# A change to a kernel

A Trainium2 kernel in raw Bass. Each change is traced through the code before it is run; then its result is given, and at the end why.

## The inputs

From the reference program:

~~~python
D_MODEL = 1024
BATCH = 1
SEQ = 512
DEPTH = 1
CHUNK = 64
Q_BLOCK = 128
HEAD_DIM = 64
N_HEADS_SB = 8
N_HEADS_FOX = 8
D_SB = N_HEADS_SB * HEAD_DIM
D_FOX = N_HEADS_FOX * HEAD_DIM
N_BRANCH = 2
IN_SIZES = (D_SB, D_SB, D_SB, D_SB,
            D_FOX, D_FOX, D_FOX, D_FOX,
            N_HEADS_FOX,
            N_BRANCH * D_MODEL)
D_IN = sum(IN_SIZES)
EPS = 1e-6
NEG_BIG = -1e30
N_MEM = 256
MIX_WIDTH = D_MODEL
DA_WIDTH = MIX_WIDTH // 2
CV_WIDTH = MIX_WIDTH - DA_WIDTH
DA_HEADS = 4
DA_VDIM = DA_WIDTH // DA_HEADS
DA_QKDIM = DA_VDIM // 2
ROT_DIM = DA_QKDIM // 4
ROPE_THETA = 500000.0
CV_KERNEL = 31
X_HEADS = 4
X_HEAD_DIM = D_MODEL // X_HEADS
D_FF = 2816
FFN_KERNEL = 3
Q_COLS = DA_HEADS * 2 * DA_QKDIM
K_COLS = DA_HEADS * 2 * DA_QKDIM
V_COLS = DA_HEADS * DA_VDIM
CV_COLS = 2 * CV_WIDTH
IN_COLS = Q_COLS + K_COLS + V_COLS + CV_COLS
_drawn_inputs = setup_inputs
def setup_inputs(seed=0):
    out = dict(first_inputs(seed))
    for name, value in second_inputs(seed + 1).items():
        if name != "x":
            out[name + "_2"] = value
    return out
def setup_inputs(seed=0):
    import zlib
    import numpy as np
    out = dict(_drawn_inputs(seed))
    spreads = {}
    factors = {'norm_g': 5.564,
     'b_gate': 8.0,
     'norm_mix_g_2': 3.1,
     'lam_q1_2': 8.0,
     'lam_k1_2': 2.839,
     'subln_g_2': 5.929,
     'cv_dw_b_2': 3.525,
     'cv_ln_g_2': 6.006,
     'cv_ln_b_2': 6.723,
     'norm_cross_g_2': 8.0,
     'norm_mem_g_2': 8.0,
     'norm_ffn_g_2': 3.988,
     'norm_final_g_2': 2.855}
    for name, (base, spread) in spreads.items():
        noise = np.random.default_rng([zlib.crc32(name.encode()), seed]).standard_normal(out[name].shape)
        drawn = base * np.exp(spread * noise) if base else spread * noise
        out[name] = __import__('jax').numpy.asarray(drawn.astype(out[name].dtype))
    for name, factor in factors.items():
        out[name] = (out[name] * factor).astype(out[name].dtype)
    return out
~~~

## The kernel

This version passes the check below. Parts that the changes do not touch are left out, as marked.

~~~python
from contextlib import ExitStack
import numpy as np
import concourse.bass as bass
from concourse import mybir
F32 = mybir.dt.float32
F32R = mybir.dt.float32r
BF16 = mybir.dt.bfloat16
I32 = mybir.dt.int32
ALU = mybir.AluOpType
ACT = mybir.ActivationFunctionType
AX_X = mybir.AxisListType.X
P = 128
T = 512
D = 1024
KC = 8
M = 256
EPS = 1e-6
NEG = -1e30
LAM_INIT = 0.2
U = 1024
PARAMS = [("norm_g", 8), ("b_ada", 24), ("b_gate", 16), ("norm_mix_g_2", 8), ("norm_cross_g_2", 8),
          ("norm_mem_g_2", 8), ("norm_ffn_g_2", 8), ("norm_final_g_2", 8), ("final_g", 8), ("subln_g_2", 1),
          ("cv_dw_b_2", 4), ("cv_ln_g_2", 4), ("cv_ln_b_2", 4), ("c", 8), ("cv_dw_w_2", 124),
          ("ffn_dw_w_2", 132), ("b_forget", 1)]
POFF = {}
_o = 0
for _n, _w in PARAMS:
# ... lines 28 to 35 stand in the diff
    c = {
        "ident": np.eye(128),
        "tri8": np.where(i[:, None] >= i[None, :], -8.0, 0.0),
        "m8": np.full((128, 128), -8.0),
        "o1024": np.full((128, 128), 2.0 ** -10),
        "o128": np.full((128, 128), 2.0 ** -7),
        "o512": np.full((128, 128), 2.0 ** -9),
# ... lines 43 to 54 stand in the diff
        out[:, o:o + 128] = c[name]
    o = N_R * 128
    for h in range(8):
        out[h, o + h] = 1.0
# ... lines 59 to 65 stand in the diff
def masks():
    row, i = np.arange(128)[:, None], np.arange(128)[None, :]
    return np.concatenate([row == i, np.where(row >= i, NEG, 0.0), np.where(i > row, NEG, 0.0)], axis=1).astype(np.float32)
class Signal:
    def __init__(self, name, step=1):
        self.name, self.step, self.sem, self.n, self.value, self.counting = name, step, None, 0, {}, True
    def up(self, *key):
        self.n += self.step
        if self.counting:
            assert key not in self.value, (self.name, key)
            self.value[key] = self.n
        else:
            assert self.value[key] == self.n, (self.name, key)
        return self.sem, self.step
    def at(self, key):
        return self.value[key]
class Nothing:
    def then_inc(self, sem, n):
        return self
class Engine:
    def __init__(self, e=None):
        self.e, self.passed, self.none = e, {}, Nothing()
    def wait_ge(self, signal, *key):
        if self.e is None:
            return
        n = signal.at(key)
        if self.passed.get(signal.name, 0) < n:
            self.passed[signal.name] = n
            self.e.wait_ge(signal.sem, n)
    def mm(self, out, lhs, rhs, start, stop, skip=False):
        return self.none if self.e is None else self.e.matmul(out, lhs, rhs, start=start, stop=stop,
                                                              skip_group_check=skip)
    def turn(self, out, in_, ident):
        return self.none if self.e is None else self.e.transpose(out, in_, ident)
    def fn(self, out, in_, func, **kw):
        return self.none if self.e is None else self.e.activation(out, in_, func, **kw)
    def tt(self, out, a, b, op):
        return self.none if self.e is None else self.e.tensor_tensor(out, a, b, op)
# ... lines 104 to 115 left out
    def zero(self, out):
        return self.none if self.e is None else self.e.memset(out, 0.0)
    def dma(self, out, in_):
        return self.none if self.e is None else self.e.dma_start(out, in_)
def f32(ap):
    return ap.bitcast(F32)
D_STEP = {0: (1, 3), 1: (1, 4), 2: (2, 0), 3: (2, 1), 4: (2, 3), 5: (2, 4), 6: (3, 0), 7: (3, 1), 8: (3, 3), 9: (3, 4)}
# ... lines 123 to 133 left out
def unit_order():
# ... lines 135 to 149 left out
    u += [("dq", 0), ("cw", 2, 0), ("dk", 0), ("cw", 2, 1), ("dq", 1)]
    done = CW_BEFORE
    for n in range(16):
        step = D_STEP.get(n, (0, 0))
        more = [("cw", 2 + x // 8, x // 2 % 4) for x in range(done, done + CW_HALVES[n]) if x % 2]
        done += CW_HALVES[n]
        u += [(("dq", "dk")[step[1] // 3], step[0])] if step[1] in (1, 4) else []
# ... lines 157 to 163 left out
    for g, (n0, n1) in enumerate(((0, 9), (9, 17), (17, 22))):
# ... lines 165 to 168 left out
PLACE = {u: j for j, u in enumerate(UNITS)}
# ... lines 170 to 175 left out
C2 = float(np.float32(np.round((2 * np.pi - C1) * 2 ** 20) / 2 ** 20))
C3 = float(2 * np.pi - C1 - C2)
MAGIC = 12582912.0
CO = N_R * 128
def build(nc, args):
# ... lines 181 to 184 left out
    def at(name, shape, dt, offset=None):
        nb = int(np.prod(shape[1:])) * (2 if dt == BF16 else 4)
        if offset is None:
            offset = off[0]
            off[0] += (nb + 31) // 32 * 32
        assert offset + nb <= 229344, (name, offset + nb)
        return nc.alloc_sbuf_tensor_at(name, list(shape), dt, offset=offset)
# ... lines 192 to 201 left out
    TM = [at(f"tm{i}", [P, T], F32) for i in range(7)]
# ... lines 203 to 213 left out
    GE = [at(f"ge{i}", [P, T], F32, sq0 + o) for i, o in enumerate((0, 4096, 6144))]
# ... lines 215 to 254 left out
    ADA = [at(f"ada{j}", [P, U], F32, o) for j, o in enumerate(o_ada)]
# ... lines 256 to 259 left out
    STb = at("stb", [P, T], F32)
# ... lines 261 to 267 left out
    CPAl = at("cpal", [P, 2, T + 30], F32R)
    o_ac, o_yc = (ac0, ac0 + 2048, cp1, cp1 + 2176), (cp0, cp0 + 2176, cp2, cp2 + 2176)
    AC = [at(f"ac{j}", [P, T], F32, o_ac[j]) for j in range(4)]
    LM = at("lm", [P, 384], F32, cp0 + 6912)
    v20 = off[0]
    V2h = at("v2h", [P, 4, T], F32R)
    V2l = at("v2l", [P, 4, T], F32R)
    dq0 = off[0]
    DQh, DQl, DKh, DKl = ([None] * 2 for _ in range(4))
    for i in range(2):
        DQh[i], DQl[i] = at(f"dqh{i}", [P, T], F32R), at(f"dql{i}", [P, T], F32R)
        DKh[i], DKl[i] = at(f"dkh{i}", [P, T], F32R), at(f"dkl{i}", [P, T], F32R)
    yf0 = off[0]
    YF = at("yf", [P, 4, T], F32)
# ... lines 282 to 289 stand in the diff
    YCl = [at(f"ycl{j}", [P, T], F32R, o_ac[j]) for j in range(4)]
    off[0] = b2
    Oh = at("oh", [P, KC, T], F32R)
    CPh = at("cph", [P, 2, T], F32R)
    Ol = at("ol", [P, KC, T], F32R, dq0)
    KV = at("kv", [P, KC, T], F32, v20)
    off[0] = yf0
    CVh = [at(f"cvh{i}", [P, 2, M], F32R) for i in range(2)]
    CVl = [at(f"cvl{i}", [P, 2, M], F32R) for i in range(2)]
    CKh = [at(f"ckh{i}", [P, 2, M], F32R) for i in range(2)]
    CKl = [at(f"ckl{i}", [P, 2, M], F32R) for i in range(2)]
    CPl = at("cpl", [P, 2, T], F32R)
    off[0] = b2
    NZ = 10
# ... lines 304 to 306 left out
    PS = [nc.alloc_psum_tensor(f"ps{i}", [P, T], F32) for i in range(8)]
    signals = []
    def sig(name, step=1):
        signals.append(Signal(name, step))
        return signals[-1]
    l_raw = [sig(f"l_raw{i}", 16) for i in range(RING)]
    l_par, l_x, l_xb, l_cont, l_con, l_msk, l_x2, l_mem, l_pos, l_lam, l_out = (
        sig(n, 16) for n in ("l_par", "l_x", "l_xb", "l_cont", "l_con", "l_msk", "l_x2", "l_mem", "l_pos", "l_lam", "l_out"))
    l_gate = [sig(f"l_gate{i}", 16) for i in range(2)]
    l_kept = [sig(f"l_kept{i}", 16) for i in range(3)]
    l_mout, l_min, l_kv = ([sig(f"{n}{i}", 16) for i in range(2)] for n in ("l_mout", "l_min", "l_kv"))
    l_back = [sig(f"l_back{i}", 16) for i in range(6)]
    l_ada = [*l_back, *l_gate, *l_kept, *l_mout, *l_min, l_kv[0]]
    s_wh, s_wl, s_unit = sig("s_wh"), sig("s_wl"), sig("s_unit")
    s_sq, s_sqhd, s_sqld, s_sum = sig("s_sq"), sig("s_sqhd"), sig("s_sqld"), sig("s_sum")
    s_add, s_root, s_sqrt, s_spread = sig("s_add"), sig("s_root"), sig("s_sqrt"), sig("s_spread")
    s_conr, s_mk, s_mod, s_ada, s_modp, s_modc, s_gain = (
        sig(n) for n in ("s_conr", "s_mk", "s_mod", "s_ada", "s_modp", "s_modc", "s_gain"))
    s_ht, s_hh, s_hl = sig("s_ht"), sig("s_hh"), sig("s_hl")
    s_vh, s_vl, s_qh, s_ql, s_kh, s_kl, s_sz = (
        sig(n) for n in ("s_vh", "s_vl", "s_qh", "s_ql", "s_kh", "s_kl", "s_sz"))
    s_z, s_relu, s_abs, s_exp, s_ln, s_sp, s_sph, s_spl = (
        sig(n) for n in ("s_z", "s_relu", "s_abs", "s_exp", "s_ln", "s_sp", "s_sph", "s_spl"))
    s_cum, s_ew, s_ewh, s_ewl, s_pv, s_gy, s_yh, s_yl = (
        sig(n) for n in ("s_cum", "s_ew", "s_ewh", "s_ewl", "s_pv", "s_gy", "s_yh", "s_yl"))
    s_fz, s_fd, s_fa, s_fp = sig("s_fz"), sig("s_fd"), sig("s_fa"), sig("s_fp")
    s_max, s_bias, s_pe, s_rc, s_pn, s_dn = (
        sig(n) for n in ("s_max", "s_bias", "s_pe", "s_rc", "s_pn", "s_dn"))
    s_turn, s_pth, s_ptl = sig("s_turn"), sig("s_pth"), sig("s_ptl")
    s_gl, s_sg, s_gp, s_gs, s_mh, s_ml, s_x = (
        sig(n) for n in ("s_gl", "s_sg", "s_gp", "s_gs", "s_mh", "s_ml", "s_x"))
# ... lines 338 to 345 stand in the diff
    s_ckh, s_ckl, s_cvh, s_cvl, s_cqx, s_cqh, s_cql, s_cn, s_oh, s_ol = (
        sig(n) for n in ("s_ckh", "s_ckl", "s_cvh", "s_cvl", "s_cqx", "s_cqh", "s_cql", "s_cn", "s_oh", "s_ol"))
    s_cbz, s_cb, s_c0, s_c1, s_c2, s_silu, s_zz, s_zh, s_zl, s_xf = (
        sig(n) for n in ("s_cbz", "s_cb", "s_c0", "s_c1", "s_c2", "s_silu", "s_zz", "s_zh", "s_zl", "s_xf"))
    def con_f(name, w=128):
        o = (CONSTS.index(name) - N_R) * 128 + 16
        return con_raw[:, o:o + w]
    def con_r(name):
        o = CONSTS.index(name) * 128
        return conr[:, o:o + 128]
    def pcol(name, j=0, rows=P):
        return par_sb[0:rows, POFF[name] + j:POFF[name] + j + 1]
    def prow(name, n, j=0):
        return par_sb[:, POFF[name] + j:POFF[name] + j + n]
    def blocks(ap, m):
        return ap.rearrange("p (m j) -> p m j", m=m)
    def ident(m):
        return con_f("ident").unsqueeze(1).to_broadcast([P, m, 128])
# ... lines 364 to 366 left out
    def tensor_program(pe):
        bank = [None] * 8
# ... lines 369 to 372 left out
        def chunks(name, b, ks, first, last, xh, xl, hs, ls, n=T):
# ... lines 374 to 385 left out
            if last:
                end.then_inc(*s_unit.up(name))
# ... lines 388 to 390 left out
        def hhalf(gen, name, part, b):
            half(name, part, b, lambda k: HH[:, k, :], lambda k: HL[:, k, :],
                 lambda k: (s_hh, gen, k), lambda k: (s_hl, gen, k))
# ... lines 394 to 398 left out
        def hproj(gen, name, b):
            hhalf(gen, name, 0, b)
            hhalf(gen, name, 1, b)
        def sums(key, b, ones, p, hs, ls, first, last, n=T):
            pe.wait_ge(hs, *key)
            pe.mm(PS[b][:, 0:n], con_r(ones), SQh[p][:, 0:n], first, False)
            pe.wait_ge(ls, *key)
            pe.mm(PS[b][:, 0:n], con_r(ones), SQl[p][:, 0:n], False, last).then_inc(*s_sum.up(*key))
        def columns(key, b, t, first=True, end=True):
            for n in range(4):
                last = pe.mm(PS[b][:, n:n + 1], t[:, 128 * n:128 * n + 128], con_f("one", 1), first and n == 0, end,
                             skip=True)
            last.then_inc(*s_sum.up(*key))
        def spread(norm, b, cols=None, of=None, m=4):
# ... lines 413 to 415 left out
            for n in range(m):
                last = pe.mm(PS[b][:, 128 * n:128 * n + 128], cols[:, n:n + 1].to_broadcast([P, 128]), con_f("ident"),
# ... lines 418 to 421 left out
        def mod_end(part, b, ma):
            take(b)
            pe.wait_ge(s_mod, part, 7)
            for f in range(8):
                last = pe.mm(PS[b][:, f:f + 1], ma[:, f * 128:(f + 1) * 128], con_f("one", 1), True, True)
            last.then_inc(*s_modp.up(part))
            bank[b] = (s_modc, (part,))
        def ada_sums(a, b, ma):
            pe.wait_ge(s_mod, a, 6)
            for f in range(4):
                pe.mm(PS[b][:, f:f + 1], ma[:, f * 128:(f + 1) * 128], con_f("one", 1), f == 0, False, skip=True)
# ... lines 433 to 438 left out
            for f in range(4, 8):
                last = pe.mm(PS[b][:, f:f + 1], ma[:, f * 128:(f + 1) * 128], con_f("one", 1), False, True, skip=True)
# ... lines 441 to 447 left out
        bank[7] = (s_sqrt, ("x",))
        spread("x", 7)
        bank[7] = (s_ht, ("1", 7))
# ... lines 451 to 456 left out
        def vproj(br, nm, gen, between=None):
            for u in range(4):
                if between:
                    between(u)
                s = PLACE[nm, u] % RING
                for t in v_rows(br):
                    if u == 0:
                        take(2 + t)
                    pe.wait_ge(s_wh, (nm, u))
                    for kk in range(2):
# ... lines 467 to 471 left out
                        pe.wait_ge(s_wl, (nm, u))
# ... lines 473 to 477 left out
                last.then_inc(*s_unit.up((nm, u)))
            for t in range(4):
                bank[2 + t] = (s_vl, (br, t))
        def qkz(br, c, what, part):
            b = qkz_bank(br, c, what)
            hhalf("1", (br + what, c), part, b)
            if part:
                bank[b] = (s_sz, (br, c)) if what == "z" else ({"q": s_ql, "k": s_kl}[what], (br, c, 1))
        def gate(n, part):
            b = 1 - n % 2
            hhalf("1", gate_unit(n), part, b)
# ... lines 489 to 519 left out
        def cum_a(h):
            for i in (3, 2, 1, 0):
                b, n = 2 + i, T - 128 * i
                take(b)
                for j in range(3, i - 1, -1):
                    nj = T - 128 * j
                    o, w = PS[b][:, 128 * (j - i):n], con_r("tri8" if i == j else "m8")
# ... lines 527 to 547 left out
        def forget(u):
            if u == 0:
                hhalf("1", ("f", 0), 0, 1)
                hhalf("1", ("f", 0), 1, 1)
# ... lines 552 to 556 left out
            if u == 3:
                pe.wait_ge(s_fd, "turned")
                for n in range(4):
                    for b in range(n + 1):
                        last = pe.mm(PS[1][0:8, 128 * n:128 * n + 128], TM[0][:, 8 * b:8 * b + 8],
                                     con_f("triu" if b == n else "one"), b == 0, b == n)
# ... lines 563 to 568 left out
        pe.mm(PS[6][:, 0:M], con_r("o1024"), MPh[:, :], True, False)
        pe.wait_ge(s_sqld, "mem")
        pe.mm(PS[6][:, 0:M], con_r("o1024"), MPl[:, :], False, True).then_inc(*s_sum.up("mem"))
        bank[6] = (s_root, ("mem", "mult"))
# ... lines 573 to 577 left out
        bank[6] = (s_root, ("mem", "out"))
# ... lines 579 to 604 left out
        def turn(b, nj, t, *key):
            take(b)
            for j in range(nj):
                last = pe.turn(PS[b][:, 128 * j:128 * j + 128], t[:, 128 * j:128 * j + 128], con_f("ident"))
# ... lines 609 to 644 left out
        def oproj(name, br, b0, yh, yl):
# ... lines 646 to 657 left out
            last.then_inc(*s_unit.up(name))
# ... lines 659 to 667 left out
        def lead_in(nm, f, b, ks, first, xh, xl, hs, ls):
            chunks((nm, f), b, ks, first, False, xh, xl, hs, ls)
        def out_proj(nm, gen, banks, xh, xl, hs, ls, following, lead=0, end=None, both=False):
            def add(f):
                if not both:
                    sums((gen, f), 7, "o1024", f - 6, s_sqhd, s_sqld, f == 6, f == 7)
                    return
                for x, g in enumerate((gen, gen + "2")):
# ... lines 676 to 680 left out
            for f in range(KC):
                b = banks[f % len(banks)]
                if f < lead:
                    chunks((nm, f), b, end, False, True, xh, xl, hs, ls)
                else:
                    half((nm, f), 0, b, xh, xl, hs, ls)
                    half((nm, f), 1, b, xh, xl, hs, ls)
# ... lines 688 to 699 left out
        bank[6] = (s_root, ("m2", "col"))
        hproj("m", ("u", 4), 1)
        spread("m", 7, sm[:, 64:68], "m2")
        bank[7] = (s_root, ("m", "out"))
        for j in range(4):
            b0, b1 = ((0, 1), (2, 3), (4, 5), (0, 1))[j]
            if j:
                hproj("m", ("u", j), b0)
            bank[b0] = (s_ux, (j, 0))
            if j == 1:
                spread("m2", 6, ncol("m"), "m")
                bank[6] = (s_root, ("m2", "out"))
            if j:
                hproj("m", ("u", 4 + j), b1)
            bank[b1] = (s_ux, (j, 1))
# ... lines 715 to 728 stand in the diff
                if q == 0:
                    take(1)
                    pe.wait_ge(s_pad, 2)
                    pe.wait_ge(s_cpl, j)
                pe.wait_ge(s_wh, ("cw", j, q))
            for x in TAPS[q][4 * part:4 * part + 4]:
                w = slice(128 * (x % 8), 128 * (x % 8) + 128)
                pe.mm(PS[1][:, :], WH[s][:, w], CPAh[:, j - 2, x:x + T], x == 0, False)
                pe.mm(PS[1][:, :], WH[s][:, w], CPAl[:, j - 2, x:x + T], False, False)
                pe.wait_ge(s_wl, ("cw", j, q))
                last = pe.mm(PS[1][:, :], WL[s][:, w], CPAh[:, j - 2, x:x + T], False, x == 30)
            if part == 1:
                last.then_inc(*s_unit.up(("cw", j, q)))
                if q == 3:
                    bank[1] = (s_ac, (j,))
        def qk_d(n):
            h, i = n // 4, n % 4
            p, m = h % 2, 128 * (i + 1)
            pe.wait_ge(s_dl, "dq", h)
            pe.wait_ge(s_dl, "dk", h)
# ... lines 749 to 751 left out
            for x, (q, k) in enumerate(((DQh, DKh), (DQh, DKl), (DQl, DKh))):
# ... lines 753 to 761 left out
        def pv_d(s):
# ... lines 763 to 774 left out
            bank[7] = (s_yf, (s,))
        def ln_mean():
            take(0)
            sums(("ln",), 0, "o512", 0, s_sqhd, s_sqld, True, True)
# ... lines 779 to 784 left out
        def kv(p, x):
# ... lines 786 to 808 left out
            last.then_inc(*s_unit.up(name))
# ... lines 810 to 816 left out
        def sub_out(h):
            spread(("sub", h), 7)
            bank[7] = (s_sub, (h,))
        def wo2(f, ks, first):
            lead_in("wo2", f, 2 + f, ks, first, *yd)
        yd = (lambda k: YDh[:, k, :] if k < 4 else YCh[k - 4][:, :], lambda k: YDl[:, k, :] if k < 4 else YCl[k - 4][:, :],
              lambda k: (s_ydh, k) if k < 4 else (s_ych, k - 4), lambda k: (s_ydl, k) if k < 4 else (s_ycl, k - 4))
        def conv(x):
            cw(2 + x // 8, x // 2 % 4, x % 2)
        def filler(n):
            for x in range(cw_done(n), cw_done(n + 1)):
                conv(x)
            if n >= KV_STEP:
                kv(n - KV_STEP, 0)
# ... lines 831 to 848 stand in the diff
                if n < KV_STEP:
                    filler(n)
                if n == KV_STEP:
                    conv(15)
                if KV_STEP < n < 14:
                    qk_d(n + 2)
                if n:
                    pv_d(n // 2 - 1)
                if n <= KV_STEP:
                    qk_d(n + 2)
                if step is not None:
                    dproj(h, step)
                if n > KV_STEP:
                    kv(n - KV_STEP, 0)
            else:
                if step is not None:
                    dproj(h, step)
                if n < 14:
                    qk_d(n + 2)
                if n in (5, 9, 13):
                    sub_sum(n // 4 - 1)
# ... lines 870 to 880 stand in the diff
                kv(n - KV_STEP, 1)
            if n == 11:
                ln_mean()
            if n == 15:
                ln_square()
        for p in range(16 - KV_STEP, 8):
            kv(p, 0)
            kv(p, 1)
            if p == 6:
                spread("lv", 0)
                bank[0] = (s_lny, (3,))
                pv_d(7)
        sub_sum(3)
        for f in range(3):
# ... lines 895 to 900 left out
        bank[0] = (s_cqx, (0,))
# ... lines 902 to 907 left out
        bank[7] = (s_root, ("c", "out"))
# ... lines 909 to 964 left out
        def up(f, b):
            hproj("f", ("up", f), b)
            bank[b] = (s_cb, (f,))
# ... lines 968 to 985 left out
        bank[0] = (s_cb, (0,))
# ... lines 987 to 989 left out
        bank[7] = (s_root, ("f", "out"))
        for g, (n0, n1) in enumerate(((0, 9), (9, 17), (17, 22))):
# ... lines 992 to 995 left out
        bank[7] = (s_sqrt, ("o",))
# ... lines 997 to 1042 left out
    def scalar_program(act):
        def hi(name):
            j = PLACE[name]
            if j >= N_ADA + RING:
                act.wait_ge(s_unit, UNITS[j - RING])
# ... lines 1048 to 1050 left out
            act.fn(WH[j % RING][:, :], RAW[j % RING][:, :], ACT.Copy).then_inc(*s_wh.up(name))
# ... lines 1052 to 1081 left out
        def vproj(br, nm, dh):
            for u in range(4):
                if u == 3:
                    for t in v_rows(br):
# ... lines 1086 to 1089 left out
                        else:
                            act.wait_ge(s_unit, (nm, 3))
                        if br == "d":
                            act.wait_ge(s_root, "m2", "cols")
                            act.fn(dh[:, t, :], PS[2 + t][:, :], ACT.Copy,
                                   scale=sm[:, 64 + t:65 + t]).then_inc(*s_vh.up(br, t))
                        else:
                            act.fn(dh[:, t, :], PS[2 + t][:, :], ACT.Copy).then_inc(*s_vh.up(br, t))
                if nm != "av" or u >= 2:
                    refill((nm, u))
        def qk_high(br, c, what, heads=(0, 1)):
            p = c % 2
            act.wait_ge(s_unit, (br + what, c))
# ... lines 1103 to 1105 left out
            for x in heads:
                own, other = HALVES[x]
                if what == "k":
                    act.fn(K2[p][x][own, :], b[own, :], ACT.Copy).then_inc(*s_kh.up(br, c, x))
                else:
                    act.fn(Q2[p][x][own, :], b[own, :], ACT.Copy)
                    act.fn(Q2[p][x][other, :], b[own, :], ACT.Copy).then_inc(*s_qh.up(br, c, x))
            if 1 in heads:
                refill((br + what, c))
        def z_gate(br, c):
            act.wait_ge(s_unit, (br + "z", c))
# ... lines 1117 to 1122 left out
        def gate(n):
            act.wait_ge(s_unit, gate_unit(n))
# ... lines 1125 to 1163 left out
        for h in range(8):
# ... lines 1165 to 1175 left out
            if h < 4:
                act.wait_ge(s_mx, 2 * h + 1)
                act.fn(MEMh[:, 2 * h:2 * h + 2, :], MEMT[:, 2 * h:2 * h + 2, :], ACT.Copy).then_inc(*s_mxh.up(h))
# ... lines 1179 to 1186 left out
        def qk_b(h):
# ... lines 1188 to 1196 left out
            for i in (3, 2, 1, 0):
                n, k = 128 * (i + 1), 4 * h + 3 - i
                act.wait_ge(s_rc, "b", h, i)
                act.fn(TM[3 - i][:, 0:n], TM[3 - i][:, 0:n], ACT.Copy, scale=scol(k, 3)).then_inc(*s_pn.up("b", h, i))
        def turn_b(h):
            for i in (3, 2, 1, 0):
# ... lines 1203 to 1207 left out
                act.fn(PTh[:, 0:i + 1, 128 * i:128 * i + 128],
                       PS[2 + i][:, 0:128 * (i + 1)].rearrange("p (j t) -> p j t", j=i + 1),
                       ACT.Copy).then_inc(*s_pth.up("b", h, i))
# ... lines 1211 to 1228 left out
        def residual(gen, f, gain, t, before):
            act.wait_ge(s_x, gen, f)
            act.wait_ge(s_unit, before)
            act.fn(HH[:, f, :], X[:, f, :], ACT.Copy, scale=gain).then_inc(*s_hh.up(gen, f))
# ... lines 1233 to 1237 left out
        for f in range(KC):
# ... lines 1239 to 1244 left out
            if f == 3:
                act.wait_ge(s_tab, 7)
                act.fn(CT[:, :], STb[:, :], ACT.Abs).then_inc(*s_taba.up("abs"))
            if f == 4:
                act.fn(STb[:, :], STb[:, :], ACT.Sin).then_inc(*s_taba.up("s"))
# ... lines 1250 to 1266 left out
        def conv(x):
            conv_out(x)
            if x % 2:
                refill(("cw", 2 + x // 8, x // 2 % 4))
        def conv_out(x):
            j = 2 + x // 8
            if x % 8 == 7:
                act.wait_ge(s_unit, ("cw", j, 3))
                act.fn(AC[j][:, :], PS[1][:, :], ACT.Identity, bias=pcol("cv_dw_b_2", j)).then_inc(*s_ac.up(j))
        d_order = [(nm, h) for h in range(4) for nm in ("dq", "dk")]
        def dproj(h, step):
            b, nm = 0, ("dq", "dk")[step // 3]
            if step % 3 != 1:
                return
# ... lines 1281 to 1289 stand in the diff
                t = TM[n % 3] if c else TM[3 + n % 2]
                act.wait_ge(s_cp, 3)
                if n >= 3 and c:
                    act.wait_ge(s_turn, "d", n - 3)
                if n >= 2 and not c:
                    act.wait_ge(s_dn, n - 2)
                act.wait_ge(s_bias, "d", n, c)
                act.fn(t[:, 0:m], PS[2 + 2 * (n % 2) + c][:, 0:m], ACT.Exp, scale=0.125, bias=scol(2 * n + c, 1),
                       accum_out=scol(2 * n + c, 2)).then_inc(*s_pe.up("d", n, c))
        def join_d(n):
            m, t1 = 128 * (n % 4 + 1), TM[3 + n % 2]
            act.wait_ge(s_rc, "d", n, 0)
            act.fn(t1[:, 0:m], t1[:, 0:m], ACT.Copy, scale=scol(2 * n, 3)).then_inc(*s_pn.up("d", n))
        def turn_d(n):
# ... lines 1304 to 1307 left out
            act.fn(ATh[:, 0:i + 1, o:o + 128], PS[6][:, 0:128 * (i + 1)].rearrange("p (j t) -> p j t", j=i + 1),
                   ACT.Copy).then_inc(*s_pth.up("d", n))
        def pv_d(s):
# ... lines 1311 to 1313 left out
            act.fn(YF[:, h, 256 * q:256 * q + 256], PS[7][:, 0:256], ACT.Copy).then_inc(*s_yf.up(s))
        def sub_sum(h):
            if h:
                act.wait_ge(s_spread, ("sub", h - 1))
            act.wait_ge(s_yf, 2 * h)
            act.wait_ge(s_yf, 2 * h + 1)
            square(RT[0][:, :], ("sub", h), YF[:, h, :])
        def kv(p):
            act.wait_ge(s_unit, kv_units(p)[1])
            act.wait_ge(s_unit, ("dk", 3))
            act.fn(KVT[:, p, :], PS[1][:, :], ACT.Copy).then_inc(*s_kv.up(p))
# ... lines 1325 to 1327 left out
        dproj(0, 1)
        conv(1)
        dproj(0, 4)
        conv(3)
        dproj(1, 1)
# ... lines 1333 to 1335 left out
        for n in range(16):
            h, step = d_step(n)
# ... lines 1338 to 1346 left out
            if step is not None:
                dproj(h, step)
# ... lines 1349 to 1388 left out
        def k_high(h):
            if h >= 2:
                act.wait_ge(s_z, "c", h - 2, 3)
            act.fn(CKh[h % 2][:, :, :], KV[:, h, :].rearrange("p (g m) -> p g m", g=2), ACT.Copy).then_inc(*s_ckh.up(h))
        def v_high(h):
            if h >= 2:
                act.wait_ge(s_pv, "c", h - 2, 1)
            else:
                act.wait_ge(s_unit, ("wo2", 7))
            act.fn(CVh[h % 2][:, :, :], KV[:, 4 + h, :].rearrange("p (g m) -> p g m", g=2),
                   ACT.Copy).then_inc(*s_cvh.up(h))
        for f in range(KC):
# ... lines 1401 to 1407 left out
            residual("c", f, pcol("norm_cross_g_2", f), square_tile(f)[:, :], ("dk", 3))
# ... lines 1409 to 1425 left out
        def turn_c(h):
            for i in range(4):
# ... lines 1428 to 1430 left out
                act.fn(CPh[:, :, 128 * i:128 * i + 128], PS[2 + i][:, 0:256].rearrange("p (j t) -> p j t", j=2),
                       ACT.Copy).then_inc(*s_pth.up("c", h, i))
        def pv_c(h):
            for g in range(2):
                act.wait_ge(s_cql, 2 * h + g)
                act.wait_ge(s_pv, "c", h, g)
                act.fn(Oh[:, 2 * h + g, :], PS[6 + g][:, :], ACT.Copy).then_inc(*s_oh.up(2 * h + g))
# ... lines 1438 to 1461 left out
        def conv(f, n, t):
# ... lines 1463 to 1468 left out
            act.fn(t[:, :], CB[(2 * n + (f >= 22)) % 4][:, 2:2 + T], ACT.Copy,
# ... lines 1470 to 1472 left out
        for g, (n0, n1) in enumerate(((0, 9), (9, 17), (17, 22))):
# ... lines 1474 to 1494 left out
    def vector_program(dve):
        def split_low(l, src, h, key, s_l):
            dve.tt(l, src, f32(h), ALU.subtract).then_inc(*s_l.up(*key))
        def root_cols(norm, b, t, key, m=4):
            n = 128 * m
            dve.wait_ge(s_sum, *key)
            dve.tt(blocks(t[:, 0:n], m), blocks(PS[b][:, 0:n], m), ident(m), ALU.mult).then_inc(*s_root.up(norm, "mult"))
# ... lines 1502 to 1539 left out
        def mod_pair(a, b):
# ... lines 1541 to 1545 left out
            dve.ts(g, g, 1.0, ALU.add).then_inc(*s_gain.up("one", a))
            dve.wait_ge(s_gain, "one", a)
# ... lines 1548 to 1599 left out
        def v_low(br, dh, dl):
            for t in v_rows(br):
# ... lines 1602 to 1605 left out
                else:
                    split_low(dl[:, t, :], PS[2 + t][:, :], dh[:, t, :], (br, t), s_vl)
        def qk_low(br, c, step, heads=(0, 1)):
            p = c % 2
            for x in heads:
                own, other = HALVES[x]
                if step == 1:
                    dve.wait_ge(s_fz, "low")
                    dve.wait_ge(s_qh, br, c, x)
                    split_low(QL0[p][x][own, :], PS[qkz_bank(br, c, "q")][own, :], Q2[p][x][own, :], (br, c, x), s_ql)
                if step == 3:
                    dve.wait_ge(s_kh, br, c, x)
                    split_low(K2[p][x][other, :], PS[qkz_bank(br, c, "k")][own, :], K2[p][x][own, :], (br, c, x), s_kl)
# ... lines 1619 to 1674 left out
        split_low(MPl[:, :], MAC[:, :], MPh[:, :], ("mem",), s_sqld)
# ... lines 1676 to 1695 left out
        dve.wait_ge(s_unit, ("f", 0))
# ... lines 1697 to 1727 left out
        def turn_b(h):
            for i in (3, 2, 1, 0):
                o = slice(128 * i, 128 * i + 128)
                dve.wait_ge(s_pth, "b", h, i)
                split_low(PTl[:, 0:i + 1, o], PS[2 + i][:, 0:128 * (i + 1)].rearrange("p (j t) -> p j t", j=i + 1),
# ... lines 1733 to 1757 left out
        for f in range(KC):
            t0, t1 = TM[2 * (f % 3)], TM[2 * (f % 3) + 1]
            for x, t in enumerate((t0, t1)):
                dve.wait_ge(s_sg, f, x)
                dve.wait_ge(s_unit, (("oa", "ob")[x], f // 2))
# ... lines 1763 to 1769 left out
        def tables(n):
            if n == 1:
                dve.wait_ge(l_pos, 0)
                dve.wait_ge(s_unit, ("ob", 3))
                dve.cp(STb[:, :], CT[:, :].bitcast(I32)).then_inc(*s_tab.up(0))
                dve.wait_ge(s_tab, 0)
                dve.ts(STb[:, :], STb[:, :], con_raw[:, 8:9], ALU.mult).then_inc(*s_tab.up(1))
                dve.wait_ge(s_tab, 1)
                dve.ts(CT[:, :], STb[:, :], float(1 / (2 * np.pi)), ALU.mult, MAGIC, ALU.add).then_inc(*s_tab.up(2))
                dve.wait_ge(s_tab, 2)
                dve.ts(CT[:, :], CT[:, :], MAGIC, ALU.subtract).then_inc(*s_tab.up(3))
            if n == 2:
                dve.wait_ge(s_tab, 3)
                dve.stt(STb[:, :], CT[:, :], -C1, STb[:, :], ALU.mult, ALU.add).then_inc(*s_tab.up(4))
                dve.wait_ge(s_tab, 4)
                dve.stt(STb[:, :], CT[:, :], -C2, STb[:, :], ALU.mult, ALU.add).then_inc(*s_tab.up(5))
            if n == 3:
                dve.wait_ge(s_tab, 5)
                dve.stt(STb[:, :], CT[:, :], -C3, STb[:, :], ALU.mult, ALU.add).then_inc(*s_tab.up(6))
                dve.wait_ge(s_tab, 6)
                dve.ts(STb[:, :], STb[:, :], -3.1415925, ALU.max, 3.1415925, ALU.min).then_inc(*s_tab.up(7))
# ... lines 1791 to 1796 left out
            if n == 4:
                dve.wait_ge(s_taba, "abs")
                dve.ts(CT[:, :], CT[:, :], -1.0, ALU.mult, float(np.pi / 2), ALU.add).then_inc(*s_tab.up("c"))
# ... lines 1800 to 1810 left out
        for f in range(KC):
            dve.wait_ge(s_unit, ("wo", f))
# ... lines 1813 to 1829 left out
        dve.recip(rc2, rc2).then_inc(*s_root.up("m2", "inv"))
        dve.wait_ge(s_root, "m2", "inv")
# ... lines 1832 to 1836 left out
        dve.tt(STb[:, :], STb[:, :], RB[:, :], ALU.mult).then_inc(*s_tab.up("st"))
# ... lines 1838 to 1842 left out
        def taps(m):
            for n in range(len(taken), min(len(taken) + m, 62)):
# ... lines 1845 to 1847 left out
                dve.wait_ge(s_pad, 0)
# ... lines 1849 to 1854 left out
        for j in range(4):
            b0, b1 = ((0, 1), (2, 3), (4, 5), (0, 1))[j]
            t1, t2 = u_tile(j, 0)[:, :], u_tile(j, 1)[:, :]
            dve.wait_ge(s_unit, ("u", j))
            dve.tt(t1, PS[b0][:, :], RB[:, :], ALU.mult).then_inc(*s_ux.up(j, 0))
            dve.wait_ge(s_unit, ("u", 4 + j))
# ... lines 1861 to 1864 left out
                dve.tt(CPF[:, j, 30:30 + T], t1, t2, ALU.mult).then_inc(*s_cp.up(j))
            else:
                dve.tt(t1, t1, t2, ALU.mult).then_inc(*s_cp.up(j))
                dve.wait_ge(s_cp, j)
                dve.cp(CPAh[:, j - 2, 30:30 + T], t1).then_inc(*s_cph.up(j))
                dve.wait_ge(s_cph, j)
                split_low(CPAl[:, j - 2, 30:30 + T], t1, CPAh[:, j - 2, 30:30 + T], (j,), s_cpl)
            if j == 1:
                spread_out("m2", 6, YF[:, 0, :])
                scale_x(range(KC))
            taps((0, 6, 6, 14)[j])
        v_low("d", V2h, V2l)
        def dproj(h, step):
            b, nm = 0, ("dq", "dk")[step // 3]
            dh, dl = ((DQh, DQl), (DKh, DKl))[step // 3]
# ... lines 1880 to 1891 stand in the diff
                if h >= 2:
                    dve.wait_ge(s_z, "d", 4 * h - 5, 1)
                dve.cp(dh[p][:, :], TM[6][:, :]).then_inc(*s_dh.up(nm, h))
                dve.wait_ge(s_dh, nm, h)
                split_low(dl[p][:, :], TM[6][:, :], dh[p][:, :], (nm, h), s_dl)
        def qk_d(n):
            for c in range(2):
                top(("d", n, c), 2 * n + c, 2 + 2 * (n % 2) + c, 128 * (n % 4 + 1), 0.125)
        def join_d(n):
            m, t1, t2 = 128 * (n % 4 + 1), TM[3 + n % 2], TM[n % 3]
            share(("d", n, 0), 2 * n)
            share(("d", n, 1), 2 * n + 1)
            dve.wait_ge(s_rc, "d", n, 1)
            dve.ts(scol(2 * n + 1, 3), scol(2 * n + 1, 3), sm[:, 24:25], ALU.mult).then_inc(*s_rc.up("d", n, 2))
# ... lines 1906 to 1908 left out
        def turn_d(n):
            i, o = n % 4, 128 * (n % 2)
            dve.wait_ge(s_pth, "d", n)
            split_low(ATl[:, 0:i + 1, o:o + 128], PS[6][:, 0:128 * (i + 1)].rearrange("p (j t) -> p j t", j=i + 1),
# ... lines 1913 to 1944 left out
        dproj(0, 1)
        taps(3)
        dproj(0, 2)
        taps(3)
        dproj(0, 4)
        taps(3)
        dproj(0, 5)
        taps(3)
        dproj(1, 1)
        qk_d(0)
        qk_d(1)
        dproj(1, 2)
        taps(2)
        join_d(0)
        for n in range(16):
            h, step = d_step(n)
            if step is not None:
                dproj(h, step)
# ... lines 1963 to 1970 left out
            if step == 4:
                dproj(h, 5)
            turn_d(n)
            if step == 1:
                dproj(h, 2)
# ... lines 1976 to 2009 left out
        def k_low(h):
            dve.wait_ge(s_ckh, h)
            split_low(CKl[h % 2][:, :, :], KV[:, h, :].rearrange("p (g m) -> p g m", g=2), CKh[h % 2][:, :, :], (h,), s_ckl)
        def v_low_c(h):
            dve.wait_ge(s_cvh, h)
            split_low(CVl[h % 2][:, :, :], KV[:, 4 + h, :].rearrange("p (g m) -> p g m", g=2), CVh[h % 2][:, :, :], (h,),
                      s_cvl)
        dve.wait_ge(s_kv, 7)
        for f in range(KC):
            dve.wait_ge(s_unit, ("wo2", f))
# ... lines 2020 to 2028 left out
        def cq(f):
            t = TM[f % 2][:, :]
            dve.wait_ge(s_unit, ("cq", f))
# ... lines 2032 to 2036 left out
            split_low(Ol[:, f, :], t, Oh[:, f, :], (f,), s_cql)
# ... lines 2038 to 2045 left out
        def turn_c(h):
            for i in range(4):
                dve.wait_ge(s_pth, "c", h, i)
                split_low(CPl[:, :, 128 * i:128 * i + 128], PS[2 + i][:, 0:256].rearrange("p (j t) -> p j t", j=2),
                          CPh[:, :, 128 * i:128 * i + 128], ("c", h, i), s_ptl)
        def pv_c(h):
            for f in (2 * h, 2 * h + 1):
                dve.wait_ge(s_oh, f)
                split_low(Ol[:, f, :], PS[6 + f % 2][:, :], Oh[:, f, :], (f,), s_ol)
# ... lines 2055 to 2076 left out
        for f in range(KC):
            dve.wait_ge(s_unit, ("co", f))
# ... lines 2079 to 2086 left out
        def conv(f, n, t):
            q = fed.index(f)
            b, cb = up_bank(n) + (f >= 22), CB[q % 4]
            dve.wait_ge(s_unit, ("up", f))
# ... lines 2091 to 2100 left out
        for g, (n0, n1) in enumerate(((0, 9), (9, 17), (17, 22))):
            for n in range(n0, n1):
# ... lines 2103 to 2109 left out
                if n >= NZ:
                    dve.wait_ge(s_unit, ("down", (n - NZ) // 8, 7))
                dve.cp(ZH[:, n % NZ, :], t2).then_inc(*s_zh.up(n))
            for f in range(KC):
                dve.wait_ge(s_unit, ("down", g, f))
# ... lines 2115 to 2122 left out
    def pool_program(pool):
        def low(name):
            j = PLACE[name]
            pool.wait_ge(l_raw[j % RING], j)
            if j >= N_ADA + RING:
                pool.wait_ge(s_unit, UNITS[j - RING])
# ... lines 2129 to 2142 left out
        for t in (*QL0[0], *QL0[1]):
            last = pool.zero(f32(t[:, :]))
# ... lines 2145 to 2149 left out
        pool.zero(f32(FT[:, :])).then_inc(*s_fz.up(0))
# ... lines 2151 to 2156 left out
                    pool.wait_ge(s_mxh, h)
                    parts(MEMl[:, 2 * h:2 * h + 2, :], MEMT[:, 2 * h:2 * h + 2, :], MEMh[:, 2 * h:2 * h + 2, :], (h,), s_mxl)
        for u in range(4):
            refill(("oa", u))
            refill(("ob", u))
            for f in (2 * u, 2 * u + 1):
                pool.wait_ge(s_mh, f)
                pool.wait_ge(s_pv, "b", 7)
                parts(mg((VBl, MG2l), f), TM[2 * (f % 3)][:, :], mg((VBh, MG2h), f), (f,), s_ml)
        for f in range(KC):
            refill(("wo", f))
        refill(("u", 0))
        refill(("u", 4))
        pool.wait_ge(s_unit, ("wo", 7))
# ... lines 2171 to 2176 stand in the diff
        for name in UNITS[PLACE["u", 1]:PLACE["wo2", 0]]:
            refill(name)
            for h in range(3):
                if name == kv_units((2, 3, 6)[h])[1]:
                    rows(h)
        for j in range(4):
            pool.wait_ge(s_ych, j)
            parts(YCl[j][:, :], AC[j][:, :], YCh[j][:, :], (j,), s_ycl)
        rows(3)
        for f in range(KC):
            refill(("wo2", f))
        for name in UNITS[PLACE["cq", 0]:PLACE["up", 0]]:
            refill(name)
# ... lines 2190 to 2192 left out
        for i in range(4):
            pool.zero(CB[i][:, 0:2]).then_inc(*s_cbz.up(i))
        for g, (n0, n1) in enumerate(((0, 9), (9, 17), (17, 22))):
            for n in range(n0, n1):
# ... lines 2197 to 2200 left out
                if n >= NZ:
                    pool.wait_ge(s_unit, ("down", (n - NZ) // 8, 7))
# ... lines 2203 to 2205 left out
    def sync_program(sp):
        def raw(j):
# ... lines 2208 to 2211 left out
            sp.dma(RAW[s][:, :], units[j]).then_inc(*l_raw[s].up(j))
        def gate(k):
            for x in range(2):
# ... lines 2215 to 2217 left out
                sp.dma(gate_tile(k, x)[:, :], gate_w[k, :, T * x:T * x + T]).then_inc(*l_gate[x].up(k))
        sp.dma(par_sb[:, :], par).then_inc(*l_par.up(0))
        sp.dma(X[:, 0:4, :], xin[:, 0:4, :]).then_inc(*l_x.up(0))
        sp.dma(con_raw[:, :], con[:, CO:NCON]).then_inc(*l_con.up(0))
        sp.dma(X[:, 4:8, :], xin[:, 4:8, :]).then_inc(*l_xb.up(0))
        for j in range(N_ADA):
            sp.dma(ADA[j][:, :], units[j]).then_inc(*l_ada[j].up("ada"))
            if j in (5, 7, 11, 13):
                raw(N_ADA + (5, 7, 11, 13).index(j))
        def keep(n):
            sp.wait_ge(s_gl, n)
            sp.dma(kept[n, :, :], GE[n % 3][:, :]).then_inc(*l_kept[n % 3].up(n))
        def back(n):
# ... lines 2231 to 2237 left out
            sp.dma(TM[n % 6][:, :], kept[n, :, :]).then_inc(*l_back[n % 6].up(n))
        b0 = PLACE["bq", 1] + 2 * RING
        for j in range(N_ADA + RING, len(UNITS)):
# ... lines 2241 to 2243 left out
            for k, first in enumerate((0, 2, 5, 7, 10, 12, 14, 15)):
# ... lines 2245 to 2249 left out
            if j == PLACE["oa", 0] + 2 * RING:
                sp.wait_ge(s_pv, "b", 7)
                sp.dma(X[:, :, :], xin).then_inc(*l_x2.up(0))
# ... lines 2253 to 2256 left out
            if j == PLACE["wo", 0] + 2 * RING:
                sp.wait_ge(s_unit, ("ob", 3))
                sp.dma(CT[:, :].bitcast(I32), posin).then_inc(*l_pos.up(0))
                sp.dma(lam(0, 256), lamin).then_inc(*l_lam.up(0))
            if j == N_ADA + RING + 1:
                sp.dma(CONT[:, :], con[:, 0:CO + 8]).then_inc(*l_cont.up(0))
                sp.dma(MKR[:, :], msk).then_inc(*l_msk.up(0))
            if j == N_ADA + RING + 2:
                sp.dma(MEMT[:, :, :], memin).then_inc(*l_mem.up(0))
            if j == PLACE[gate_unit(5)] + 2 * RING:
                sp.wait_ge(s_mxl, 3)
                sp.dma(kept_m[0, :, :], f32(MEMh[:, :, :]).rearrange("p k m -> p (k m)")).then_inc(*l_mout[0].up(0))
                sp.dma(kept_m[1, :, :], f32(MEMl[:, :, :]).rearrange("p k m -> p (k m)")).then_inc(*l_mout[1].up(0))
            if j == PLACE["dk", 3] + 2 * RING:
                sp.wait_ge(s_unit, ("dk", 3))
                for x, t in enumerate((MTh, MTl)):
                    sp.wait_ge(l_mout[x], 0)
                    sp.dma(f32(t[:, :, :]).rearrange("p k m -> p (k m)"), kept_m[x, :, :]).then_inc(*l_min[x].up(0))
            if j == PLACE["cv", 3, 1] + 2 * RING:
                sp.wait_ge(s_pv, "d", 7)
                for x, (p0, p1) in enumerate(((0, 6), (6, 8))):
                    sp.wait_ge(s_kv, p1 - 1)
                    sp.dma(KV[:, p0:p1, :], KVT[:, p0:p1, :]).then_inc(*l_kv[x].up(0))
            raw(j)
        for f in range(KC):
            sp.wait_ge(s_xf, f)
            sp.dma(out[f * 128:(f + 1) * 128, :], X[:, f, :]).then_inc(*l_out.up(f))
# ... lines 2284 to 2296 left out
def pack_units(order, w):
    def cols(a, c0, n=128, k0=0, nk=8):
        blk = a[128 * k0:128 * (k0 + nk), c0:c0 + n]
        if blk.shape[1] < n:
            blk = np.concatenate([blk, np.zeros((blk.shape[0], n - blk.shape[1]), blk.dtype)], axis=1)
# ... lines 2302 to 2305 left out
    res = np.zeros((len(order), 128, U), np.float32)
    for n, u in enumerate(order):
        k = u[0]
        if k == "ada":
            r, c0 = slice(128 * u[2], 128 * u[2] + 128), 512 * u[1]
            b = np.concatenate([wada[r, 1024 + c0:1536 + c0], wada[r, c0:512 + c0]], axis=1)
# ... lines 2312 to 2326 left out
        elif k == "dq":
            b = cols(win2, 128 * u[1])
        elif k == "dk":
# ... lines 2330 to 2332 left out
        elif k == "cw":
            b = np.zeros((128, U), np.float32)
            for i, x in enumerate(TAPS[u[2]]):
                np.fill_diagonal(b[:, 128 * i:128 * i + 128], w["cv_dw_w_2"][0][x, 128 * u[1]:128 * u[1] + 128])
# ... lines 2337 to 2352 left out
def pack_params(w):
    res = np.zeros((128, NPAR), np.float32)
    for name, n in PARAMS:
        a = np.asarray(w[name])
# ... lines 2357 to 2366 left out
def kernel(**inputs):
    import concourse.bacc as bacc
    from concourse.bass_utils import run_bass_kernel_spmd
    w = {k: np.asarray(v) for k, v in inputs.items()}
    arrays = {
        "units": pack_units(UNITS, w),
        "gate_w": np.ascontiguousarray(w["w_ada"][0][:, 2048:3072].reshape(KC, 128, 1024)),
# ... lines 2374 to 2376 left out
        "xin": np.ascontiguousarray(w["x"][0].T.reshape(KC, 128, T).transpose(1, 0, 2)),
        "memin": np.ascontiguousarray(w["mem_2"][0].T.reshape(KC, 128, M).transpose(1, 0, 2)),
        "posin": np.ascontiguousarray(np.broadcast_to(w["positions_2"][0], (128, T))),
        "lamin": np.ascontiguousarray(np.broadcast_to(np.concatenate(
# ... lines 2381 to 2388 left out
    return np.ascontiguousarray(r.results[0]["out"].T).reshape(1, T, D)
~~~

## The check

Each version is built for the chip and then run in the instruction-level simulator with its race detector on. The run must end, and the outputs must be finite and agree with the reference within bounds. A version can fail by a data race, a semaphore race, a deadlock, NaN or inf, wrong values, a read of memory that it has not written, or a refusal by the build. The simulator fills memory that was never written with NaN and refuses most reads of bytes that still belong to an earlier tile. The race detector takes semaphore waits and drains, with what follows from them, as order. Queue order serves between TensorE's matmuls and transposes, except in the row-tile case below; on another engine it does not order a compute instruction's write after an earlier compute instruction's read, whatever the distance. It also counts as data races, when nothing orders them, two engines on one PSUM bank and 32-partition quadrant, reads included; two matmuls from different row tiles of one tiling mode into one bank and quadrant; and two Pool instructions in which different Q7 cores both read or both write the same 16 partitions, the cores being counted from each operand's start partition. A wait on an engine's compute instruction covers its earlier compute instructions. Most reads of SBUF or PSUM bytes last written under another tensor's name are refused, padding included.

## Change 1, to the kernel above

~~~diff
--- before.py
+++ after.py
@@ -28,8 +28,8 @@
     POFF[_n] = _o
     _o += _w
 NPAR = _o
-CONSTS = ["tri8", "m8", "o1024", "o128", "o512", "rot", "ident", "triu", "one"]
-N_R = 6
+CONSTS = ["tri8", "m8", "o1024", "o128", "o512", "ident", "triu", "one"]
+N_R = 5
 NCON = len(CONSTS) * 128 + 16
 def constants():
     i = np.arange(128)
@@ -43,12 +43,6 @@
         "triu": np.where(i[:, None] <= i[None, :], 1.0, 0.0),
         "one": np.ones((128, 128)),
     }
-    rot = np.zeros((128, 128))
-    for g in (0, 64):
-        for j in range(8):
-            rot[g + 8 + j, g + j] = -1.0
-            rot[g + j, g + 8 + j] = 1.0
-    c["rot"] = rot
     out = np.zeros((128, NCON), np.float32)
     for n, name in enumerate(CONSTS):
         o = n * 128 + (16 if n >= N_R else 0)
@@ -59,7 +53,7 @@
         out[64 + h, o + h] = 1.0
     inv = np.power(np.float32(500000.0), -(np.arange(0, 16, 2, dtype=np.float32) / np.float32(16)))
     for g in (0, 64):
-        out[g:g + 8, o + 8] = inv
+        out[g:g + 8, o + 8] = -inv
         out[g + 8:g + 16, o + 8] = inv
     out[:, o + 9] = EPS
     return out
@@ -282,8 +276,8 @@
     ATh = at("ath", [P, 4, 256], F32R)
     ATl = at("atl", [P, 4, 256], F32R)
     RT = [at(f"rt{i}", [P, T], F32) for i in range(2)]
-    RTh = at("rth", [P, T], F32R)
-    RTl = at("rtl", [P, T], F32R)
+    RX = at("rx", [P, T], F32)
+    RS = at("rs", [P, T], F32)
     YDh = at("ydh", [P, 4, T], F32R, dq0)
     YDl = at("ydl", [P, 4, T], F32R, yf0)
     YCh = [at(f"ych{j}", [P, T], F32R, o_yc[j]) for j in range(4)]
@@ -338,8 +332,8 @@
     s_fm, s_tab, s_taba, s_taa, s_xn = sig("s_fm"), sig("s_tab"), sig("s_taba"), sig("s_taa"), sig("s_xn")
     s_ux, s_us, s_cp, s_cph, s_cpl, s_pad, s_tap, s_ac = (
         sig(n) for n in ("s_ux", "s_us", "s_cp", "s_cph", "s_cpl", "s_pad", "s_tap", "s_ac"))
-    s_rh, s_rl, s_rx, s_rot, s_dh, s_dl, s_yf = (
-        sig(n) for n in ("s_rh", "s_rl", "s_rx", "s_rot", "s_dh", "s_dl", "s_yf"))
+    s_rh, s_rx, s_dh, s_dl, s_yf = sig("s_rh"), sig("s_rx"), sig("s_dh"), sig("s_dl"), sig("s_yf")
+    l_rot = sig("l_rot", 16)
     s_lnp, s_lnd, s_lny, s_lna, s_ych, s_ycl, s_sub, s_ydh, s_ydl = (
         sig(n) for n in ("s_lnp", "s_lnd", "s_lny", "s_lna", "s_ych", "s_ycl", "s_sub", "s_ydh", "s_ydl"))
     s_mac, s_mx, s_mxh, s_mxl, s_kv = sig("s_mac"), sig("s_mx"), sig("s_mxh"), sig("s_mxl"), sig("s_kv")
@@ -715,14 +709,9 @@
         vproj("d", "dv", "m")
         def dproj(h, step):
             b, nm = 0, ("dq", "dk")[step // 3]
-            if step % 3 < 2:
-                hhalf("m", (nm, h), step % 3, b)
-                return
-            pe.wait_ge(s_rl, nm, h)
-            pe.wait_ge(s_rx, nm, h, 1)
-            pe.mm(PS[b][:, :], con_r("rot"), RTh[:, :], True, False)
-            pe.mm(PS[b][:, :], con_r("rot"), RTl[:, :], False, True).then_inc(*s_rot.up(nm, h))
-            bank[b] = (s_rx, (nm, h, 2))
+            hhalf("m", (nm, h), step % 3, b)
+            if step % 3:
+                bank[b] = (s_rx, (nm, h, 1))
         def cw(j, q, part):
             s = PLACE["cw", j, q] % RING
             if part == 0:
@@ -831,18 +820,15 @@
         dproj(0, 0)
         dproj(0, 1)
         conv(0)
-        dproj(0, 2)
         conv(1)
         dproj(0, 3)
         dproj(0, 4)
         conv(2)
-        dproj(0, 5)
         conv(3)
         dproj(1, 0)
         dproj(1, 1)
         qk_d(0)
         qk_d(1)
-        dproj(1, 2)
         for n in range(16):
             h, step = d_step(n)
             if n % 2 == 0:
@@ -870,11 +856,7 @@
                 if n in (7, 11, 15):
                     sub_out(n // 4 - 1)
                 filler(n)
-            if step == 4:
-                dproj(h, 5)
             turn_d(n)
-            if step == 1:
-                dproj(h, 2)
             if n == KV_STEP:
                 kv(0, 0)
             if n >= KV_STEP:
@@ -1281,9 +1263,16 @@
             act.wait_ge(s_unit, (nm, h))
             n = d_order.index((nm, h))
             if n:
-                act.wait_ge(s_rot, *d_order[n - 1])
-            act.fn(RTh[:, :], PS[b][:, :], ACT.Copy).then_inc(*s_rh.up(nm, h))
+                act.wait_ge(l_rot, *d_order[n - 1], 3)
+            act.fn(RX[:, :], PS[b][:, :], ACT.Copy).then_inc(*s_rh.up(nm, h))
             refill((nm, h))
+            act.wait_ge(s_rh, nm, h)
+            if n:
+                act.wait_ge(s_rx, *d_order[n - 1], 2)
+            else:
+                act.wait_ge(s_pad, 3)
+            for x, o in enumerate((0, 8, 64, 72)):
+                act.dma(RS[o:o + 8, :], RX[o ^ 8:(o ^ 8) + 8, :]).then_inc(*l_rot.up(nm, h, x))
         def qk_d(n):
             m = 128 * (n % 4 + 1)
             for c in range(2):
@@ -1880,12 +1869,11 @@
             p = h % 2
             if step % 3 == 1:
                 dve.wait_ge(s_rh, nm, h)
-                split_low(RTl[:, :], PS[b][:, :], RTh[:, :], (nm, h), s_rl)
                 dve.wait_ge(s_tab, "st")
                 dve.tt(TM[5][:, :], PS[b][:, :], CT[:, :], ALU.mult).then_inc(*s_rx.up(nm, h, 1))
             if step % 3 == 2:
-                dve.wait_ge(s_rot, nm, h)
-                dve.tt(TM[6][:, :], PS[b][:, :], STb[:, :], ALU.mult).then_inc(*s_rx.up(nm, h, 2))
+                dve.wait_ge(l_rot, nm, h, 3)
+                dve.tt(TM[6][:, :], RS[:, :], STb[:, :], ALU.mult).then_inc(*s_rx.up(nm, h, 2))
                 dve.wait_ge(s_rx, nm, h, 2)
                 dve.tt(TM[6][:, :], TM[6][:, :], TM[5][:, :], ALU.add).then_inc(*s_rx.up(nm, h, 3))
                 dve.wait_ge(s_rx, nm, h, 3)
@@ -2171,6 +2159,7 @@
         pool.zero(CPF[:, :, 0:30]).then_inc(*s_pad.up(0))
         pool.zero(f32(CPAh[:, :, 0:30])).then_inc(*s_pad.up(1))
         pool.zero(f32(CPAl[:, :, 0:30])).then_inc(*s_pad.up(2))
+        pool.zero(RS[:, :]).then_inc(*s_pad.up(3))
         def rows(h):
             pool.wait_ge(s_ydh, h)
             parts(YDl[:, h, :], YF[:, h, :], YDh[:, h, :], (h,), s_ydl)
~~~

### Trace

1. The hunks, in order.
- `CONSTS` loses "rot", and `N_R` goes from 6 to 5. `CO`, `NCON` and the `con_f`/`con_r` offsets follow.
- The rotation matrix is gone.
- Column `o + 8` holds `-inv` on rows g..g+7.
- `RTh`/`RTl` (F32R) become `RX`/`RS` (F32), 2048 bytes each.
- `s_rl` and `s_rot` go; `l_rot` with step 16 arrives.
- PE `dproj` keeps only the projection halves in bank 0, and the bank release is `s_rx (nm,h,1)`.
- PE calls `dproj(0,2)`, `(0,5)`, `(1,2)`, `(h,5)` and `(h,2)` are removed.
- ACT copies bank 0 to `RX`, then issues four 8-row DMAs into `RS`.
- DVE drops the low split and multiplies `RS` by `STb`.
- Pool zeroes `RS` with `s_pad` key 3.

2. Constants. "ident", "triu" and "one" are now indices 5, 6 and 7. `con_f` gives (5-5)*128+16 = 16, and `constants()` puts them at n*128+16, which relative to `CO`=640 is also 16. `con_raw` loads `con[:, CO:NCON]`, of width 400, as before. `con_r("o512")` is index 4, below `N_R`. `con_raw[:, 8:9]` is column `o + 8` with o = `N_R`*128. The offsets agree. The declarations of `conr` and `CONT` are left out.

3. Is the rotation the same? The old matmul is lhsT.T @ rhs, so `rot[g+8+j, g+j] = -1` gave out[g+j] = -x[g+8+j], and out[g+8+j] = x[g+j]. The new copies, for o = 0, 8, 64, 72, have sources 8, 0, 72, 64, each 8 rows. `RS` rows 0..7 hold x[8..15] unsigned, and rows 8..15 hold x[0..7]. The sign has to come from `STb`: the angle is position times `-inv` on rows g..g+7. The reduction (MAGIC rounding, C1, C2, C3, clamp to ±3.1415925) is symmetric, and `ACT.Sin` then gives the negative sine. The cosine goes through `ACT.Abs`, then -|a| + pi/2, so it does not see the sign. Rows 16..63 and 80..127 have inv 0, hence sine 0, and need finite `RS`. The product is the required one.

4. Are those other rows of `RS` finite and written under that name? `pool.zero(RS[:, :])` covers all 128 partitions. ACT at n = 0 takes `act.wait_ge(s_pad, 3)` before its DMAs, and DVE reads after `dve.wait_ge(l_rot, nm, h, 3)`, so the zero is ordered ahead of both the DMA writes and the read.

5. The `l_rot` counts. Trip 0 (dq,0): 16, 32, 48, 64; the wait is for 64, everything that can have been posted. The Trainium skill's DMA page warns that later DMAs sharing a semaphore can fill an earlier one's count. Trip 1 would post towards 128, but ACT first waits `s_rx (dq,0,2)`, and DVE issues that multiply only after passing 64. The middle trip (dk,1) waits 256 and the last (dk,3) waits 512, each the full sum, with the next group held back likewise. No partial set of completions meets a wait.

6. `RX` and `RS` reuse. ACT writes `RX` for n after `act.wait_ge(l_rot, *d_order[n-1], 3)`, so the four DMA reads have ended. The DMA reads follow `act.wait_ge(s_rh, nm, h)`, which covers ACT's own pending write. `RS` is overwritten after `s_rx (prev,2)`, the completion of its DVE reader. DMAs from ACT are legal on HWDGE, plain and without a cast, and may start at partition 8.

7. Bank 0. ACT reads it for `RX`; DVE waits `s_rh` before reading it for `TM[5]`, so the two do not collide. PE's next take waits `s_rx (nm,h,1)`, and that follows `s_rh`, so both readers are covered. D_STEP yields steps 0, 1, 3 and 4 only; `step % 3` gives parts 0 and 1. The later `ln_mean` take at n = 11 sees the release of (dk,3), projected at n = 9.

8. Which orders did the removed PE rotation carry? Formerly the rotation waited `s_rx (nm,h,1)`, and DVE's `s_rot` wait then covered every DVE instruction before that multiply. This matters for `TM[6]`: `split_low(dl, TM[6], ...)` of the previous projection reads it, and the next `s_rx (nm,h,2)` multiply writes it. Queue order does not serve on DVE. Ahead of the loop, the new chain through ACT reaches only to `s_rx (prev,2)`, which precedes that split. Is there another cover?
- (dq,0) to (dk,0): between them lie `taps(3)`, `dproj(0,4)`, `taps(3)`. Taps taken before are 0+6+6+14 = 26, then 3, so the first group here is taps 29, 30, 31 and the next is 32, 33, 34. Within one accumulator a tap accumulates onto an earlier one; if the two accumulators run in turn, tap 30 would have to wait on 29, issued after the split. The body with `s_tap` is left out.
- (dk,0) to (dq,1): `qk_d(0)` and `qk_d(1)` run `top`, a maximum followed by a bias; its body is not printed, but `s_max` points to a self wait.
- From (dq,1) on: `join_d` has the printed `dve.wait_ge(s_rc, "d", n, 1)`, a wait on DVE's own earlier step, issued after the split.
So the lost cover is replaced in the loop by a printed line, and ahead of the loop by dependent chains that are only inferred.

9. `TM[5]`: its reader is the add `s_rx (nm,h,3)`, and DVE waits for that add before going on. It remains ordered.

10. Deadlock. ACT's dproj(0,4) waits `s_rx (dq,0,2)`, from DVE's dproj(0,2), which needs only ACT's DMAs of dproj(0,1) and `taps(3)`. At n = 1, ACT waits `s_rx (dq,1,2)`, which DVE issues before the loop, after `qk_d(1)`; ACT's own need for its exponentials lies ahead of it. At n = 3 it waits (dk,1,2), given in DVE's trip n = 1. At n = 9 it waits (dq,3,2), given at n = 7. Pool's fourth `s_pad` depends on ("wo",7) and on what the refills of ("u",0) and ("u",4), ahead of it in Pool's queue, wait for. No cycle appears.

11. Space and old tenants. From `yf0`: YF 8192, ATh 4096, ATl 4096, RT 4096, so `RX` starts at +20480 and `RS` at +22528, the places of `RTh` and `RTl`. The cross buffers from `yf0` take eight times 2048 plus 4096 = 20480 and end just before `RX`. No growth. `RX` is first written where `RTh` was. `RS` is written earlier, behind `pool.wait_ge(s_unit, ("wo", 7))`. Could an older tenant be live? The merge operands feed the "wo" matmuls, and the attention matmuls come before those, so PE is finished with both sets of operands; the zeroes of CPF, CPAh and CPAl stand at the same point. Which names share +22528 is left out, and so is `u_tile`.

12. Weighing. Values, counts, bank release and reuse of `RX`/`RS` close on printed lines. The riskiest new access is the rewrite of `TM[6]` without the PE detour, closed by `dve.wait_ge(s_rc, "d", n, 1)` in the loop and by the tap and maximum chains before it. Next comes the early zero of `RS`, behind the ("wo",7) wait. If either fails, a data race would be the form. The forecast is a pass.

Verdict before the run: it passes the check (chance of passing: 75 in 100).

### Result

The version passed the check. It also gave the right result on a Trainium2 chip.

## Why change 1 passed

A near version failed with a data race:

~~~text
PsumBankConflict: PSUM bank conflict (core 0): DVE READ(ps0) and the earlier Activation READ(ps0) both use PSUM bank 0, partitions 0-31, and nothing orders them: the earlier instruction is Activation instruction #435 and engine DVE is only synchronized with Activation instructions through #433.
Prior Instruction I-8367 : ACT Activation wait:S[s_unit]>=78 out=[dt.float32@rx_172_set:[[512, 128], [1, 512]]] in=[dt.float32@ps0_set:[[512, 128], [1, 512]], 0, 1, 0] func=ActivationFunctionType.Copy  update:S[s_rh]++1
[cut]
~~~

From that version to this one:

~~~diff
--- before.py
+++ after.py
@@ -710,6 +710,4 @@
         def dproj(h, step):
             b, nm = 0, ("dq", "dk")[step // 3]
-            if step % 3 == 0 and (nm, h) != ("dq", 0):
-                pe.wait_ge(s_rh, *(("dk", h - 1) if nm == "dq" else ("dq", h)))
             hhalf("m", (nm, h), step % 3, b)
             if step % 3:
@@ -1871,5 +1869,5 @@
             p = h % 2
             if step % 3 == 1:
-                dve.wait_ge(s_unit, (nm, h))
+                dve.wait_ge(s_rh, nm, h)
                 dve.wait_ge(s_tab, "st")
                 dve.tt(TM[5][:, :], PS[b][:, :], CT[:, :], ALU.mult).then_inc(*s_rx.up(nm, h, 1))
~~~

ACT and DVE both read all of bank 0 after each projection: `act.fn(RX[:, :], PS[b][:, :], ACT.Copy).then_inc(*s_rh.up(nm, h))` and `dve.tt(TM[5][:, :], PS[b][:, :], CT[:, :], ALU.mult)`. Two reads by different engines in one PSUM bank and quadrant must be ordered. The check states this rule, and the Trainium skill's PSUM page measures a collision even between two reads. The line that orders them is `dve.wait_ge(s_rh, nm, h)` in DVE's step 1.

The near version had `dve.wait_ge(s_unit, (nm, h))` there. That only shows the matmuls are finished, so both readers could start together. Its message names exactly this pair: a DVE READ of ps0 against the Activation READ writing `rx_172_set`, Activation instruction #435, with DVE synchronized only through #433.

The same wait makes the PE side sound. The near version held PE with `pe.wait_ge(s_rh, ...)` before a new projection. Here `bank[b] = (s_rx, (nm, h, 1))` is enough, because that increment now comes from an instruction behind the `s_rh` wait and so covers ACT's read as well as DVE's.

The value path also holds: `-inv` moves the rotation's sign into `STb`, `pool.zero(RS[:, :])` makes the uncopied rows finite, and each `l_rot` wait asks for the full sum.

The trace in hindsight. The forecast was right. Step 7 decided it: it names ACT's and DVE's reads of bank 0, the `s_rh` wait between them, and the bank release that covers both. Step 12 ranks `TM[6]` as the riskiest access instead; the near version's run points to bank 0.

Recounted: `CO` 640, width 400, `l_rot` 64, 256 and 512, `RX` at +20480 and the cross buffers 20480 bytes.

Step 8 rests partly on left-out lines: the tap and `top` bodies, and the `join_d` calls inside the loop; only `join_d(0)` before the loop is printed. Step 11 leaves the earlier tenants of `RS` open. The pass settles for the checker that `TM[6]` is ordered and `RS` clashes with no tenant.

To carry over. When an on-chip matmul step is replaced by a copy on one engine while another engine reads the same PSUM bank, check that one reader waits for the other's completion and not only for the matmul. Then check that the bank's release comes from the later reader.
